# A change to a kernel

A Trainium2 kernel in Tile. Each change is traced through the code before it is run; then its result is given, and at the end why.

## The inputs

From the reference program:

~~~python
D_MODEL = 1024
BATCH = 1
SEQ = 512
DEPTH = 2
N_MIXERS = 2
N_SSD = (DEPTH + 1) // 2
N_GMLP = DEPTH // 2
SSD_EXPAND = 2
SSD_INNER = SSD_EXPAND * D_MODEL
SSD_HEADDIM = 64
SSD_HEADS = SSD_INNER // SSD_HEADDIM
SSD_GROUPS = 8
SSD_STATE = 128
SSD_CONV_DIM = SSD_INNER + 2 * SSD_GROUPS * SSD_STATE
SSD_IN_DIM = 2 * SSD_INNER + 2 * SSD_GROUPS * SSD_STATE + SSD_HEADS
CONV_K = 4
CHUNK = 128
DT_MIN = 0.001
DT_MAX = 0.1
GMLP_INNER = 2 * D_MODEL
GMLP_GROUPS = 16
GMLP_GROUP_DIM = GMLP_INNER // GMLP_GROUPS
GMLP_CHUNK = 128
FFN_DIM = int(math.ceil((8 * D_MODEL / 3) / 256) * 256)
PLE_DIM = 256
RMS_EPS = 1e-6
LN_EPS = 1e-5
kernel_name = 'hybrid_ssd_gmlp_trunk'
_first_inputs = setup_inputs
_narrow_inputs = setup_inputs
~~~

The reference program's inputs, by name, type and shape:

~~~text
x: float32 [1, 512, 1024]
p: float32 [2, 1, 512, 256]
norm_mix: float32 [2, 1024]
norm_ffn: float32 [2, 1024]
ssd_w_in: float32 [1, 1024, 6176]
ssd_conv_w: float32 [1, 4, 4096]
ssd_conv_b: float32 [1, 4096]
ssd_dt_bias: float32 [1, 32]
ssd_a_log: float32 [1, 32]
ssd_d: float32 [1, 32]
ssd_norm_w: float32 [1, 2048]
ssd_w_out: float32 [1, 2048, 1024]
gmlp_w_in: float32 [1, 1024, 4096]
gmlp_b_in: float32 [1, 4096]
gmlp_ln_w: float32 [1, 2048]
gmlp_ln_b: float32 [1, 2048]
gmlp_w_s: float32 [1, 16, 128, 128]
gmlp_b_s: float32 [1, 16, 128]
gmlp_w_out: float32 [1, 2048, 1024]
ffn_w_gate: float32 [2, 1024, 2816]
ffn_w_up: float32 [2, 1024, 2816]
ffn_w_down: float32 [2, 2816, 1024]
ple_w_proj: float32 [2, 256, 1024]
ple_norm: float32 [2, 1024]
ple_gate_norm: float32 [2, 1024]
ple_w_gate: float32 [2, 1024, 1024]
final_norm: float32 [1024]
~~~

## The kernel

This version passes the check below.

~~~python
from contextlib import ExitStack
import concourse.bass as bass
import concourse.tile as tile
from concourse import mybir
from concourse.masks import make_identity
from concourse._compat import with_exitstack
F32 = mybir.dt.float32
F32R = mybir.dt.float32r
AF = mybir.ActivationFunctionType
ALU = mybir.AluOpType
P = 128
S = 512
DM = 1024
KD = DM // P
FF = 2816
NCH = 4
SI = 2048
RMS_EPS = 1e-6
LN_EPS = 1e-5
PRI = 400
def f32(ap):
    return ap.bitcast(F32)
class Weights:
    def __init__(self, tc, raw_pool, hl_pool, ahead=2):
        self.tc, self.nc, self.raw_pool, self.hl_pool, self.ahead = tc, tc.nc, raw_pool, hl_pool, ahead
        self.raws, self.units = [], []
        self.loaded = self.split = self.taken = 0
        self.tiles = {}
    def add(self, dmas, views):
        r = len(self.raws)
        self.raws.append([dmas, None])
        for v in views:
            self.units.append((r, v))
    def _load(self, r):
        while self.loaded <= min(r, len(self.raws) - 1):
            raw = self.raw_pool.tile([P, 2048], F32, tag="wraw", name=f"wraw{self.loaded}")
            for dst, src in self.raws[self.loaded][0]:
                self.nc.sync.dma_start(out=dst(raw), in_=src)
            self.raws[self.loaded][1] = raw
            self.loaded += 1
    def _split(self, i):
        nc = self.nc
        while self.split <= min(i, len(self.units) - 1):
            n = self.split
            r, view = self.units[n]
            self._load(r + 1)
            src = view(self.raws[r][1])
            a, b = src.shape[1], src.shape[2]
            hi = self.hl_pool.tile([P, 1024], F32R, tag="whi", name=f"whi{n}")
            lo = self.hl_pool.tile([P, 1024], F32R, tag="wlo", name=f"wlo{n}")
            hi = hi[:, : a * b].rearrange("p (a b) -> p a b", b=b)
            lo = lo[:, : a * b].rearrange("p (a b) -> p a b", b=b)
            nc.scalar.activation(hi, src, AF.Copy)
            nc.vector.tensor_tensor(lo, src, f32(hi), op=ALU.subtract)
            self.tiles[n] = (hi, lo)
            self.split += 1
    def get(self, n=1):
        i = self.taken
        with self.tc.high_priority(offset=PRI):
            self._split(i + max(n, self.ahead))
        self.taken += n
        return [self.tiles.pop(i + j) for j in range(n)]
@with_exitstack
def trunk(ctx: ExitStack, tc: tile.TileContext, x, p, norm_mix, norm_ffn, ssd_w_in, ssd_conv_w,
          ssd_conv_b, ssd_dt_bias, ssd_a_log, ssd_d, ssd_norm_w, ssd_w_out, gmlp_w_in, gmlp_b_in,
          gmlp_ln_w, gmlp_ln_b, gmlp_w_s, gmlp_b_s, gmlp_w_out, ffn_w_gate, ffn_w_up, ffn_w_down,
          ple_w_proj, ple_norm, ple_gate_norm, ple_w_gate, final_norm, out):
    nc = tc.nc
    act = nc.scalar.activation
    tt = nc.vector.tensor_tensor
    stt = nc.vector.scalar_tensor_tensor
    mm = nc.tensor.matmul
    cp = ctx.enter_context(tc.tile_pool(name="cp", bufs=1))
    hp = ctx.enter_context(tc.tile_pool(name="hp", bufs=1))
    raw_pool = ctx.enter_context(tc.tile_pool(name="wr", bufs=2))
    hl_pool = ctx.enter_context(tc.tile_pool(name="wh", bufs=3))
    wk = ctx.enter_context(tc.tile_pool(name="wk", bufs=1))
    psp = ctx.enter_context(tc.tile_pool(name="psp", bufs=8, space=bass.MemoryType.PSUM))
    names = iter(range(10**6))
    BUFS = {"zs": 4, "acc": 2, "xsT": 4, "BT": 1, "CT": 2, "Btok": 1, "xdt": 2, "xdd": 1,
            "prev": 1, "x3": 1, "rhi": 1, "rlo": 1, "lm": 2, "cbm": 1, "yt": 1, "u": 2, "sq": 2, "rs": 2}
    def work(tag, dt=F32):
        return wk.tile([P, S], dt, tag=tag, name=f"{tag}_{next(names)}", bufs=BUFS[tag])
    def slot(tag, dt=F32):
        return hp.tile([P, S], dt, tag=tag, name=f"{tag}_{next(names)}")
    sets = ["x", "g"]
    def xslot(k):
        return slot(f"{sets[0]}h{k}", F32R), slot(f"{sets[0]}l{k}", F32R)
    def gslot(k):
        return slot(f"{sets[1]}h{k}", F32R), slot(f"{sets[1]}l{k}", F32R)
    def bank():
        return psp.tile([P, S], F32, tag="ps", name=f"ps_{next(names)}")
    W = Weights(tc, raw_pool, hl_pool)
    def add_cols(src, col, kb, cols, units=None):
        v = src.rearrange("(k p) n -> p k n", p=P)
        W.add([(lambda t, kb=kb, cols=cols: t[:, : kb * cols].rearrange("p (k n) -> p k n", n=cols),
                v[:, :, col : col + cols])],
              [lambda t, kb=kb, cols=cols, m=m: t[:, : kb * cols].rearrange("p (k n) -> p k n", n=cols)
               [:, :, m * P : (m + 1) * P] for m in range(cols // P)])
    def add_proj(i):
        v = ple_w_proj[i].rearrange("(k p) n -> p k n", p=P)
        W.add([(lambda t: t.rearrange("p (k n) -> p k n", n=DM), v)],
              [lambda t, m=m: t.rearrange("p (k n) -> p k n", n=DM)[:, :, m * S : (m + 1) * S] for m in range(2)])
    def add_rows(src, row, kb):
        v = src[row * P : (row + kb) * P].rearrange("(k p) n -> p k n", p=P)
        W.add([(lambda t: t.rearrange("p (k n) -> p k n", n=DM), v)],
              [lambda t, m=m: t.rearrange("p (k n) -> p k n", n=DM)[:, :, m * S : (m + 1) * S] for m in range(2)])
    w_in0 = ssd_w_in[0]
    w_in0v = w_in0.rearrange("(k p) n -> p k n", p=P)
    def add_ffn(i):
        for part in FFN_PARTS:
            if i and part[0] == 8:
                add_proj(1)
            for j in range(part[0], part[1], 2):
                add_cols(ffn_w_gate[i], j * P, KD, 256)
                add_cols(ffn_w_up[i], j * P, KD, 256)
            kb = part[1] - part[0]
            for m in range(4):
                add_cols(ffn_w_down[i][part[0] * P : part[1] * P], m * 256, kb, 256)
    FFN_PARTS = ((0, 8), (8, 16), (16, 22))
    def add_dt():
        v128 = lambda t: t[:, :1024].rearrange("p (k n) -> p k n", n=P)
        W.add([(lambda t: v128(t)[:, :, :32], w_in0v[:, :, 6144:6176]),
               (lambda t: v128(t)[:, :, 32:], w_in0v[:, :, 6048:6144])], [v128])
    def add_group(g):
        W.add([(lambda t: t.rearrange("p (k n) -> p k n", n=256)[:, :, :P], w_in0v[:, :, 4096 + g * P : 4096 + (g + 1) * P]),
               (lambda t: t.rearrange("p (k n) -> p k n", n=256)[:, :, P:], w_in0v[:, :, 5120 + g * P : 5120 + (g + 1) * P])],
              [lambda t, m=m: t.rearrange("p (k n) -> p k n", n=256)[:, :, m * P : (m + 1) * P] for m in range(2)])
        if g == 0:
            add_dt()
        if g == 5:
            for m in range(4):
                add_cols(ssd_w_out[0][0:1024], m * 256, 8, 256)
        add_cols(w_in0, 2048 + g * 256, KD, 256)
        add_cols(w_in0, g * 256, KD, 256)
    for g in range(8):
        add_group(g)
    add_proj(0)
    for m in range(4):
        add_cols(ssd_w_out[0][1024:1792], m * 256, 6, 256)
    add_rows(ssd_w_out[0], 14, 2)
    add_ffn(0)
    for m in range(4):
        add_cols(ple_w_gate[0], m * 256, KD, 256)
    for n in range(4):
        for h2 in range(2):
            v = gmlp_w_in[0][h2 * 512 : (h2 + 1) * 512, 2048 + n * 512 : 2048 + (n + 1) * 512]
            W.add([(lambda t: t.rearrange("p (k n) -> p k n", n=512), v.rearrange("(k p) n -> p k n", p=P))],
                  [lambda t, m=m: t.rearrange("p (k n) -> p k n", n=512)[:, 2 * m : 2 * m + 2] for m in range(2)])
    for half in range(2):
        for j in range(4):
            add_cols(gmlp_w_in[0], half * 1024 + j * 256, KD, 256)
        for m in range(4):
            add_cols(gmlp_w_out[0][half * 1024 : (half + 1) * 1024], m * 256, 8, 256)
    add_ffn(1)
    for m in range(4):
        add_cols(ple_w_gate[1], m * 256, KD, 256)
    ident = cp.tile([P, P], F32, name="ident")
    make_identity(nc, ident)
    ones = cp.tile([P, P], F32, name="ones")
    nc.vector.memset(ones, 1.0)
    U = cp.tile([P, P], F32, name="U")
    nc.gpsimd.memset(U, 1.0)
    nc.gpsimd.affine_select(out=U, in_=U, pattern=[[1, P]], compare_op=ALU.is_ge, fill=0.0, base=0, channel_multiplier=-1)
    Lm = work("yt")[:, :P]
    nc.gpsimd.memset(Lm, 1.0)
    nc.gpsimd.affine_select(out=Lm, in_=Lm, pattern=[[-1, P]], compare_op=ALU.is_gt, fill=0.0, base=0, channel_multiplier=1)
    Lr = cp.tile([P, P], F32R, name="Lr")
    nc.vector.tensor_copy(Lr, Lm)
    eps6 = cp.tile([P, 1], F32, name="eps6")
    nc.vector.memset(eps6, RMS_EPS)
    eps5 = cp.tile([P, 1], F32, name="eps5")
    nc.vector.memset(eps5, LN_EPS)
    rowN, rowA, rowB, rowC = work("rlo")[:, :P], work("Btok")[:, :P], work("cbm")[:, :P], work("prev")[:, :P]
    nc.scalar.dma_start(out=rowN[:16], in_=norm_mix.rearrange("i (b q) -> (i b) q", q=P))
    x_tok = []
    for c in range(NCH):
        a, b = slot(f"gh{2 * c}"), slot(f"gh{2 * c + 1}")
        nc.sync.dma_start(out=a, in_=x[0, c * P : (c + 1) * P, :S])
        nc.sync.dma_start(out=b, in_=x[0, c * P : (c + 1) * P, S:])
        x_tok.append((a, b))
    W._load(0)
    q = nc.gpsimd
    q.dma_start(out=rowA, in_=ssd_conv_w[0].rearrange("j (b q) -> (j b) q", q=P))
    nc.vector.memset(rowB[:32], 0.0)
    for dst, src in (((16, 32), norm_ffn.rearrange("i (b q) -> (i b) q", q=P)),
                     ((32, 64), ssd_conv_b[0].rearrange("(b q) -> b q", q=P)),
                     ((64, 80), ssd_norm_w[0].rearrange("(b q) -> b q", q=P)),
                     ((80, 96), ple_norm.rearrange("i (b q) -> (i b) q", q=P)),
                     ((112, 128), ple_gate_norm.rearrange("i (b q) -> (i b) q", q=P))):
        q.dma_start(out=rowB[dst[0] : dst[1]], in_=src)
    d2 = cp.tile([P, 2], F32, name="d2")
    q.dma_start(out=d2[96:112], in_=ssd_d[0].rearrange("(b h) -> b h", h=2))
    nc.gpsimd.tensor_copy(rowB[96:112].rearrange("b (h e) -> b h e", e=64),
                          d2[96:112].unsqueeze(2).to_broadcast([16, 2, 64]))
    dtb = cp.tile([P, 32], F32, name="dtb")
    alog = cp.tile([P, 32], F32, name="alog")
    q.dma_start(out=dtb, in_=ssd_dt_bias.partition_broadcast(P).rearrange("q o h -> q (o h)"))
    q.dma_start(out=alog, in_=ssd_a_log.partition_broadcast(P).rearrange("q o h -> q (o h)"))
    for dst, src in (((0, 8), final_norm.rearrange("(b q) -> b q", q=P)),
                     ((8, 24), gmlp_b_in[0, 0:2048].rearrange("(b q) -> b q", q=P)),
                     ((24, 40), gmlp_ln_w[0].rearrange("(b q) -> b q", q=P)),
                     ((40, 56), gmlp_ln_b[0].rearrange("(b q) -> b q", q=P))):
        q.dma_start(out=rowC[dst[0] : dst[1]], in_=src)
    p_tok = [None, None]
    def load_p(i):
        t = [slot("e6"), slot("e7")]
        for j in range(2):
            nc.gpsimd.dma_start(
                out=t[j].rearrange("q (c d) -> q c d", d=256),
                in_=p[i, 0, j * 256 : (j + 1) * 256].rearrange("(c q) d -> q c d", q=P))
        p_tok[i] = t
    def tr(ps, src):
        nc.tensor.transpose(ps, src, ident)
    pcols = cp.tile([P, 4, P], F32, name="pcols")
    def mm3(ps, wh, wl, xh, xl, start, stop):
        mm(ps, wl, xh, start=start, stop=False)
        mm(ps, wh, xl, start=False, stop=False)
        mm(ps, wh, xh, start=False, stop=stop)
    def split(src, hi, lo):
        act(hi, src, AF.Copy)
        tt(lo, src, f32(hi), op=ALU.subtract)
    def rstd_bcast(ps, eps):
        rs = work("rs")
        act(rs, ps, AF.Sqrt, bias=eps)
        nc.vector.reciprocal(rs, rs)
        return rs
    def ple_embed(i, spare):
        load_ps = bank()
        ph, pl = [], []
        for kb in range(2):
            ps = bank() if kb else load_ps
            for c in range(NCH):
                tr(ps[:, c * P : (c + 1) * P], p_tok[i][c // 2][:, (c % 2) * 256 + kb * P : (c % 2) * 256 + (kb + 1) * P])
            t = work("acc")
            nc.vector.tensor_copy(t, ps)
            h_, l_ = spare()
            split(t, h_, l_)
            ph.append(h_)
            pl.append(l_)
        E, accum = [], None
        for m2 in range(2):
            (wh, wl), = W.get()
            for mi in range(4):
                m = m2 * 4 + mi
                ps = bank()
                for k in range(2):
                    mm3(ps, wh[:, k, mi * P : (mi + 1) * P], wl[:, k, mi * P : (mi + 1) * P], ph[k], pl[k], k == 0, k == 1)
                e = slot(f"e{m}")
                act(e, ps, AF.Identity, scale=pcol(80 + i * 8 + m))
                accum = sq_accum(ps, accum, m)
                E.append(e)
        def finish():
            rs = stat(accum, eps6)
            for m in range(8):
                nc.gpsimd.tensor_tensor(E[m], E[m], rs, op=ALU.mult)
        return E, finish
    def sq_accum(src, accum, k, scale=1.0 / 32):
        sq = work("sq")
        act(sq, src, AF.Square, scale=scale)
        if accum is None:
            return sq
        nc.gpsimd.tensor_tensor(sq, sq, accum, op=ALU.add)
        return sq
    def stat(accum, eps):
        ps = bank()
        mm(ps, ones, accum, start=True, stop=True)
        return rstd_bcast(ps, eps)
    def pcol(n):
        return pcols[:, 1, n : n + 1]
    def pcolC(n):
        return pcols[:, 2, n : n + 1]
    def pcolN(n):
        return pcols[:, 3, n : n + 1]
    def to_columns(j, rows, n):
        ps = bank()
        nc.tensor.transpose(ps[:, :n], rows[:n], ident[:n, :n])
        nc.vector.tensor_copy(pcols[:, j, :n], ps[:, :n])
    H = [None] * KD
    Xh, Xl = [None] * KD, [None] * KD
    ss = cp.tile([P, NCH], F32, name="ss")
    ss2 = cp.tile([P, NCH, 2], F32, name="ss2")
    for c in range(NCH):
        for hf in range(2):
            dump = work("u")
            act(dump, x_tok[c][hf], AF.Square, scale=1.0 / 32, accum_out=ss2[:, c, hf : hf + 1])
    tt(ss, ss2[:, :, 0], ss2[:, :, 1], op=ALU.add)
    rtok = cp.tile([P, NCH], F32, name="rtok")
    act(rtok, ss, AF.Sqrt, bias=eps6)
    nc.vector.reciprocal(rtok, rtok)
    diag = work("xdd")
    for c in range(NCH):
        nc.vector.tensor_scalar_mul(diag[:, c * P : (c + 1) * P], ident, rtok[:, c : c + 1])
    ps = bank()
    mm(ps, ones, diag, start=True, stop=True)
    rs = work("rs")
    act(rs, ps, AF.Copy)
    to_columns(3, rowN, 16)
    for k in range(KD):
        ps = bank()
        for c in range(NCH):
            tr(ps[:, c * P : (c + 1) * P], x_tok[c][k // 4][:, (k % 4) * P : (k % 4 + 1) * P])
        H[k] = slot(f"h{k}")
        act(H[k], ps, AF.Copy)
        t = work("acc")
        stt(t, H[k], pcolN(k), rs, op0=ALU.mult, op1=ALU.mult)
        Xh[k], Xl[k] = xslot(k)
        act(Xh[k], t, AF.Copy)
        (nc.gpsimd if k % 2 else nc.vector).tensor_tensor(Xl[k], t, f32(Xh[k]), op=ALU.subtract)
    to_columns(0, rowA, P)
    to_columns(1, rowB, P)
    to_columns(2, rowC, 56)
    class Norm:
        def __init__(self, col, tok=None, swap=False):
            self.col, self.tok, self.accum, self.rs = col, tok, None, None
            if swap:
                nonlocal Xh, Xl
                Xh, Xl = [None] * KD, [None] * KD
                sets.reverse()
        def block(self, k):
            w = self.col(k)
            Xh[k], Xl[k] = xslot(k)
            act(Xh[k], H[k], AF.Identity, scale=w)
            stt(Xl[k], H[k], w, f32(Xh[k]), op0=ALU.mult, op1=ALU.subtract)
            self.accum = sq_accum(H[k], self.accum, k)
        def rstd(self):
            if self.rs is None:
                if self.tok is not None:
                    rstd_tok(self.accum, self.tok)
                self.rs = stat(self.accum, eps6)
            return self.rs
    def rstd_tok(accum, dst):
        ps = bank()
        for c in range(NCH):
            mm(ps[:, 2 * c : 2 * c + 2], accum[:, c * P : (c + 1) * P], ones[:, :2], start=True, stop=True)
        act(dst.rearrange("q c o -> q (c o)"), ps[:, : 2 * NCH], AF.Sqrt, bias=eps6)
        nc.vector.reciprocal(dst, dst)
    def gemm(n, KB, hi, lo, evac, outer=0, before=None):
        m = 0
        while m < n:
            cnt = outer if m == 0 and outer > 1 else 1
            us = W.get(cnt)
            if before is not None:
                before()
            pss = [bank() for _ in range(cnt)]
            for k in range(KB):
                for (wh, wl), ps in zip(us, pss):
                    mm3(ps, wh[:, k], wl[:, k], hi[k], lo[k], k == 0, k == KB - 1)
            for ps in pss:
                evac(m, ps)
                m += 1
    def conv_silu(b, ps, dst):
        a = work("acc")
        act(a, ps, AF.Identity, scale=pcols[:, 0, 96 + b : 97 + b], bias=pcol(32 + b))
        for j in (2, 1, 0):
            d = 3 - j
            stt(a[:, d:], ps[:, : S - d], pcols[:, 0, j * 32 + b : j * 32 + b + 1], a[:, d:], op0=ALU.mult, op1=ALU.add)
        act(dst, a, AF.Silu)
    GH, GL = [None] * KD, [None] * KD
    grp = {}
    def in_proj(g):
        d = {"xs": [], "zs": []}
        grp[g] = d
        def bc(m, ps):
            t = work("CT" if m else "BT")
            conv_silu((24 if m else 16) + g, ps, t)
            d["C" if m else "B"] = t
        def xs(m, ps):
            t = work("xsT")
            conv_silu(2 * g + m, ps, t)
            d["xs"].append(t)
        def z(m, ps):
            t = work("zs")
            act(t, ps, AF.Silu)
            d["zs"].append(t)
        return bc, xs, z
    def hb(t, g, c0, c1):
        return t[:, c0:c1, 4 * g : 4 * g + 4].unsqueeze(3).to_broadcast([P, c1 - c0, 4, 64])
    def v3(t):
        return t.rearrange("q (h e) -> q h e", e=64)
    def v4(t):
        return t.rearrange("q (c h e) -> q c h e", h=4, e=64)
    def hc(t, g, c, n=64):
        return t[:, c, 4 * g : 4 * g + 4].unsqueeze(2).to_broadcast([P, 4, n])
    def ssd(g):
        d = grp.pop(g)
        BT, CT, xsT, zs = d["B"], d["C"], d["xs"], d["zs"]
        sl = [slice(c * P, (c + 1) * P) for c in range(NCH)]
        segs = {}
        def seg(c):
            rh, rl = work("rhi", F32R), work("rlo", F32R)
            for r, src in ((rl, dal), (rh, dah)):
                nc.gpsimd.tensor_tensor(r.rearrange("q (h l) -> q h l", l=P), U.unsqueeze(1).to_broadcast([P, 4, P]),
                                        hc(src, g, c, P), op=ALU.mult)
            ps = bank()
            mm(ps, Lr, rl, start=True, stop=False)
            mm(ps, Lr, rh, start=False, stop=True)
            lm = work("lm")
            act(lm, ps, AF.Exp)
            l3 = lm.rearrange("q (h l) -> q h l", l=P)
            tt(l3, l3, cbm[:, sl[c]].unsqueeze(1).to_broadcast([P, 4, P]), op=ALU.mult)
            segs[c] = lm
        def y(c, yt):
            lm = segs.pop(c)
            psy = bank()
            for hh in range(4):
                mm(psy[:, hh * 64 : (hh + 1) * 64], lm[:, hh * P : (hh + 1) * P],
                   xdt[c // 2][:, (c % 2) * 256 + hh * 64 : (c % 2) * 256 + (hh + 1) * 64], start=True, stop=True)
            if c == 0:
                nc.vector.tensor_copy(yt, psy[:, :256])
            else:
                mm(psy[:, 256:], CT[:, sl[c]], prev[c - 1], start=True, stop=True)
                tt(v3(yt), v3(psy[:, 256:]), hc(ecs, g, c), op=ALU.mult)
                tt(yt, yt, psy[:, :256], op=ALU.add)
        us = []
        def tail(c2, yt):
            ps = bank()
            for cc in range(2):
                for b in range(2):
                    tr(ps[:, b * 256 + cc * P : b * 256 + (cc + 1) * P], yt[:, cc * 256 + b * P : cc * 256 + (b + 1) * P])
            for b in range(2):
                if c2 == 0:
                    us.append(work("u"))
                o = us[b][:, c2 * 256 : (c2 + 1) * 256]
                stt(o, xsT[b][:, c2 * 256 : (c2 + 1) * 256], pcol(96 + 2 * g + b), ps[:, b * 256 : (b + 1) * 256],
                    op0=ALU.mult, op1=ALU.add)
                tt(o, o, zs[b][:, c2 * 256 : (c2 + 1) * 256], op=ALU.mult)
        ps = bank()
        for c in range(NCH):
            mm(ps[:, sl[c]], BT[:, sl[c]], CT[:, sl[c]], start=True, stop=True)
        cbm = work("cbm")
        tt(cbm.rearrange("q (c l) -> q c l", l=P), ps.rearrange("q (c l) -> q c l", l=P),
           U.unsqueeze(1).to_broadcast([P, NCH, P]), op=ALU.mult)
        ps = bank()
        for c in range(NCH):
            tr(ps[:, sl[c]], BT[:, sl[c]])
        Btok = work("Btok")
        act(Btok, ps, AF.Copy)
        xdt = []
        for c2 in range(2):
            ps = bank()
            for cc in range(2):
                for b in range(2):
                    tr(ps[:, cc * 256 + b * P : cc * 256 + (b + 1) * P], xsT[b][:, sl[2 * c2 + cc]])
            t = work("xdt")
            tt(v4(t), v4(ps), hb(dt, g, 2 * c2, 2 * c2 + 2), op=ALU.mult)
            xdt.append(t)
        x01, p01, x3 = work("xdd"), work("prev"), work("x3")
        nc.gpsimd.tensor_tensor(v4(x01), v4(xdt[0]), hb(dec, g, 0, 2), op=ALU.mult)
        nc.gpsimd.tensor_tensor(v3(x3[:, :256]), v3(xdt[1][:, :256]), hc(dec, g, 2), op=ALU.mult)
        xdd = [x01[:, :256], x01[:, 256:], x3[:, :256]]
        prev = [p01[:, :256], p01[:, 256:], x3[:, 256:]]
        yield
        seg(0)
        seg(1)
        yield
        pst = [bank(), bank()]
        for c in range(3):
            mm(pst[c // 2][:, (c % 2) * 256 : (c % 2 + 1) * 256], Btok[:, sl[c]], xdd[c], start=True, stop=True)
        nc.vector.tensor_copy(prev[0], pst[0][:, :256])
        for c in (1, 2):
            nc.gpsimd.tensor_tensor(v3(prev[c]), v3(prev[c - 1]), hc(cd, g, c), op=ALU.mult)
            tt(prev[c], prev[c], pst[c // 2][:, (c % 2) * 256 : (c % 2 + 1) * 256], op=ALU.add)
        yt = work("yt")
        y(0, yt[:, :256])
        seg(2)
        yield
        y(1, yt[:, 256:])
        seg(3)
        yield
        tail(0, yt)
        yt = work("yt")
        y(2, yt[:, :256])
        yield
        y(3, yt[:, 256:])
        yield
        tail(1, yt)
        accum = sq_accum(us[1], sq_accum(us[0], None, 0, scale=1.0 / 16), 1, scale=1.0 / 16)
        yield
        rs = stat(accum, eps5)
        for b in range(2):
            k = 2 * (g % 4) + b
            GH[k], GL[k] = gslot(k)
            stt(us[b], us[b], pcol(64 + 2 * g + b), rs, op0=ALU.mult, op1=ALU.mult)
            split(us[b], GH[k], GL[k])
    def add_h(m, ps):
        tt(H[m], H[m], ps, op=ALU.add)
    bc, xs, z = in_proj(0)
    gemm(2, KD, Xh, Xl, bc, outer=2)
    dtT = work("lm")
    gemm(1, KD, Xh, Xl, lambda m, ps: nc.vector.tensor_copy(dtT[:32], ps[:32]))
    ps_dt = bank()
    for c in range(NCH):
        nc.tensor.transpose(ps_dt[:, c * 32 : (c + 1) * 32], dtT[:32, c * P : (c + 1) * P], ident[:32, :32])
    def ct(name):
        return cp.tile([P, NCH, 32], F32, name=name)
    tmp = work("xdd").rearrange("q (n c h) -> q n c h", c=NCH, h=32)
    v, e_, s_, s2 = (tmp[:, n] for n in range(4))
    dt, da = ct("dt"), ct("da")
    tt(v, ps_dt[:, :P].rearrange("q (c h) -> q c h", h=32), dtb.unsqueeze(1).to_broadcast([P, NCH, 32]), op=ALU.add)
    act(s_, v, AF.Abs)
    act(e_, s_, AF.Exp, scale=-1.0)
    nc.vector.tensor_scalar_add(s_, e_, 2.0)
    nc.vector.reciprocal(s_, s_)
    tt(s_, s_, e_, op=ALU.mult)
    tt(s2, s_, s_, op=ALU.mult)
    nc.vector.tensor_scalar(dt, s2, 2.0 / 17, 2.0 / 15, op0=ALU.mult, op1=ALU.add)
    for n in (13, 11, 9, 7, 5, 3, 1):
        tt(dt, dt, s2, op=ALU.mult)
        nc.vector.tensor_scalar_add(dt, dt, 2.0 / n)
    tt(dt, dt, s_, op=ALU.mult)
    stt(dt, v, 0.0, dt, op0=ALU.max, op1=ALU.add)
    act(alog, alog, AF.Exp)
    stt(da, dt, -1.0, alog.unsqueeze(1).to_broadcast([P, NCH, 32]), op0=ALU.mult, op1=ALU.mult)
    dal = cp.tile([P, NCH, 32], F32, name="dal")
    dar = cp.tile([P, NCH, 32], F32R, name="dar")
    act(dar, da, AF.Copy)
    dah = f32(dar)
    tt(dal, da, dah, op=ALU.subtract)
    gemm(2, KD, Xh, Xl, xs)
    ecs, dec, cd = ct("ecs"), ct("dec"), ct("cd")
    ps = bank()
    daf = da.rearrange("q c h -> q (c h)")
    for j, mat in enumerate((U, f32(Lr), ones)):
        mm(ps[:, j * P : (j + 1) * P], mat, daf, start=True, stop=True)
    for j, dst in enumerate((ecs, dec, cd)):
        act(dst.rearrange("q c h -> q (c h)"), ps[:, j * P : (j + 1) * P], AF.Exp)
    load_p(0)
    running = []
    def step():
        for gen in list(running):
            try:
                next(gen)
            except StopIteration:
                running.remove(gen)
    for g in range(8):
        if g:
            bc, xs, z = in_proj(g)
            gemm(2, KD, Xh, Xl, bc, before=step)
            if g == 5:
                gemm(8, 8, GH, GL, add_h)
            gemm(2, KD, Xh, Xl, xs, before=step)
        gemm(1, KD, Xh, Xl, z, before=step)
        running.append(ssd(g))
        gemm(1, KD, Xh, Xl, lambda m, ps: z(1, ps), before=step)
    step()
    ks = iter(range(2))
    E, finish = ple_embed(0, lambda: xslot(next(ks)))
    gemm(1, 6, GH, GL, add_h, before=step)
    finish()
    gemm(7, 6, GH, GL, lambda m, ps: add_h(m + 1, ps), before=step)
    assert not running
    def last_rows(after):
        for m2 in range(2):
            (wh, wl), = W.get()
            for mi in range(4):
                m = m2 * 4 + mi
                ps = bank()
                for k in range(2):
                    mm3(ps, wh[:, k, mi * P : (mi + 1) * P], wl[:, k, mi * P : (mi + 1) * P], GH[6 + k], GL[6 + k], k == 0, k == 1)
                add_h(m, ps)
                after(m)
    nf = Norm(lambda k: pcol(16 + k))
    last_rows(nf.block)
    def ffn(norm, after, embed=None):
        for pi, (b0, b1) in enumerate(FFN_PARTS):
            finish = None
            if pi == 1 and embed is not None:
                E[:], finish = embed()
            for j in range(b0, b1, 2):
                if j > b0 and finish is not None:
                    finish()
                    finish = None
                gate = [None, None]
                def on_gate(m, ps):
                    rs = norm.rstd()
                    a = work("acc")
                    tt(a, ps, rs, op=ALU.mult)
                    s = work("zs")
                    act(s, a, AF.Silu)
                    nc.gpsimd.tensor_tensor(s, s, rs, op=ALU.mult)
                    gate[m] = s
                def on_up(m, ps):
                    k = j - b0 + m
                    t = work("xsT")
                    tt(t, ps, gate[m], op=ALU.mult)
                    GH[k], GL[k] = gslot(k)
                    split(t, GH[k], GL[k])
                gemm(2, KD, Xh, Xl, on_gate, outer=2 if j == 0 else 0)
                gemm(2, KD, Xh, Xl, on_up)
            def on_down(m, ps, last=pi == 2):
                add_h(m, ps)
                if last:
                    after(m)
            gemm(8, b1 - b0, GH, GL, on_down, outer=2)
    def ple_gate(norm, xh, xl, E, after):
        def on(m, ps):
            a = work("acc")
            tt(a, ps, norm.rstd(), op=ALU.mult)
            s = work("zs")
            act(s, a, AF.Sigmoid)
            nc.gpsimd.tensor_tensor(s, s, E[m], op=ALU.mult)
            tt(H[m], H[m], s, op=ALU.add)
            after(m)
        gemm(8, KD, xh, xl, on, outer=2)
    npg = Norm(lambda k: pcol(112 + k))
    ffn(nf, npg.block)
    xh, xl = Xh, Xl
    rtok1 = cp.tile([P, NCH, 2], F32, name="rtok1")
    nm1 = Norm(lambda k: pcolN(8 + k), tok=rtok1, swap=True)
    ple_gate(npg, xh, xl, E, nm1.block)
    bsb = [work("prev"), work("CT"), work("lm"), work("lm")]
    for j in range(4):
        nc.scalar.dma_start(out=bsb[j].rearrange("q (g t) -> q g t", t=P),
                            in_=gmlp_b_s[0, 4 * j : 4 * j + 4].partition_broadcast(P))
    binb = [work("xdt"), work("xdt"), work("xdd"), work("x3")]
    for j in range(4):
        nc.scalar.dma_start(out=binb[j], in_=gmlp_b_in[0, 2048 + j * S : 2048 + (j + 1) * S].partition_broadcast(P))
    wsT = [work("rhi"), work("rlo"), work("cbm"), work("Btok")]
    for j in range(4):
        w = work("zs")
        nc.scalar.dma_start(out=w.rearrange("t (g s) -> t g s", s=P), in_=gmlp_w_s[0, 4 * j : 4 * j + 4].rearrange("g t s -> t g s"))
        ps = bank()
        for gg in range(4):
            tr(ps[:, gg * P : (gg + 1) * P], w[:, gg * P : (gg + 1) * P])
        tt(wsT[j].rearrange("s (g t) -> s g t", t=P), ps.rearrange("s (g t) -> s g t", t=P),
           U.unsqueeze(1).to_broadcast([P, 4, P]), op=ALU.mult)
        ps = bank()
        mm(ps, ones, wsT[j], start=True, stop=True)
        for gg in range(4):
            sl = slice(gg * P, (gg + 1) * P)
            stt(bsb[j][:, sl], ps[:, sl], pcolC(40 + 4 * j + gg), bsb[j][:, sl], op0=ALU.mult, op1=ALU.add)
    V = [[None] * 4 for _ in range(NCH)]
    stats = cp.tile([P, NCH, 4, 6], F32, name="stats")
    mv = cp.tile([P, NCH, 2], F32, name="mv")
    for n in range(4):
        pss = [bank() for _ in range(NCH)]
        for kk in range(4):
            (wh, wl), = W.get()
            for k2 in range(2):
                k = 2 * kk + k2
                for c in range(NCH):
                    sl = slice(c * P, (c + 1) * P)
                    mm3(pss[c], Xh[k][:, sl], Xl[k][:, sl], wh[:, k2], wl[:, k2], k == 0, k == KD - 1)
        rs = nm1.rstd()
        for c in range(NCH):
            t = work("acc")
            stt(t, pss[c], rtok1[:, c, 0:1], binb[n], op0=ALU.mult, op1=ALU.add)
            V[c][n] = slot(f"e{4 * n + c}") if n < 2 else work("zs" if n == 2 else "xsT")
            act(V[c][n], t, AF.Gelu)
            nc.vector.bn_stats(stats[:, c, n], V[c][n])
    for c in range(NCH):
        nc.vector.bn_aggr(mv[:, c], stats[:, c].rearrange("q a b -> q (a b)"))
    sd = cp.tile([P, NCH], F32, name="sd")
    act(sd, mv[:, :, 1], AF.Sqrt, bias=eps5)
    nc.vector.reciprocal(sd, sd)
    for n in range(4):
        for c in range(NCH):
            nc.vector.tensor_scalar(V[c][n], V[c][n], mv[:, c, 0:1], sd[:, c : c + 1], op0=ALU.subtract, op1=ALU.mult)
    nf1 = Norm(lambda k: pcol(24 + k))
    for half in range(2):
        def on_u(m, ps):
            g = half * 8 + m
            j, gg = g // 4, g % 4
            a = work("acc")
            tt(a, ps, rs, op=ALU.mult)
            uu = work("u")
            act(uu, a, AF.Gelu, bias=pcolC(8 + g))
            pm = bank()
            for c in range(NCH):
                mm(pm[:, c * P : (c + 1) * P], V[c][j][:, gg * P : (gg + 1) * P], wsT[j][:, gg * P : (gg + 1) * P], start=True, stop=True)
            mx = work("BT" if m % 2 else "CT")
            stt(mx.rearrange("d (c t) -> d c t", t=P), pm.rearrange("d (c t) -> d c t", t=P), pcolC(24 + g),
                bsb[j][:, gg * P : (gg + 1) * P].unsqueeze(1).to_broadcast([P, NCH, P]), op0=ALU.mult, op1=ALU.add)
            nc.gpsimd.tensor_tensor(mx, mx, uu, op=ALU.mult)
            GH[m], GL[m] = gslot(m)
            split(mx, GH[m], GL[m])
        gemm(8, KD, Xh, Xl, on_u)
        def on_out(m, ps):
            add_h(m, ps)
            if half:
                nf1.block(m)
        gemm(8, 8, GH, GL, on_out, outer=2)
    npg1 = Norm(lambda k: pcol(120 + k))
    load_p(1)
    ffn(nf1, npg1.block, lambda: ple_embed(1, lambda: (work("lm", F32R), work("xdt", F32R))))
    fin = {"accum": None}
    HW = [None] * KD
    def last(m):
        fin["accum"] = sq_accum(H[m], fin["accum"], m)
        HW[m] = slot(f"xl{m}")
        act(HW[m], H[m], AF.Identity, scale=pcolC(m))
    ple_gate(npg1, Xh, Xl, E, last)
    rtok2 = cp.tile([P, NCH, 2], F32, name="rtok2")
    rstd_tok(fin["accum"], rtok2)
    for c in range(NCH):
        for hf in range(2):
            ps = bank() if hf else bank()
            for kk in range(4):
                tr(ps[:, kk * P : (kk + 1) * P], HW[4 * hf + kk][:, c * P : (c + 1) * P])
            o = slot(f"xh{2 * c + hf}")
            if hf:
                act(o, ps, AF.Identity, scale=rtok2[:, c, 0:1])
            else:
                nc.vector.tensor_scalar_mul(o, ps, rtok2[:, c, 0:1])
            (nc.sync if hf else nc.scalar).dma_start(out=out[0, c * P : (c + 1) * P, hf * S : (hf + 1) * S], in_=o)
_INS = ['x', 'p', 'norm_mix', 'norm_ffn', 'ssd_w_in', 'ssd_conv_w', 'ssd_conv_b', 'ssd_dt_bias',
        'ssd_a_log', 'ssd_d', 'ssd_norm_w', 'ssd_w_out', 'gmlp_w_in', 'gmlp_b_in', 'gmlp_ln_w',
        'gmlp_ln_b', 'gmlp_w_s', 'gmlp_b_s', 'gmlp_w_out', 'ffn_w_gate', 'ffn_w_up', 'ffn_w_down',
        'ple_w_proj', 'ple_norm', 'ple_gate_norm', 'ple_w_gate', 'final_norm']
_OUTS = [((1, 512, 1024), 'float32')]
def kernel(**inputs):
    import numpy as _np
    import concourse.bacc as _bacc
    import concourse.tile as _tile
    from concourse import mybir as _mybir
    from concourse.bass_utils import run_bass_kernel_spmd as _run
    nc = _bacc.Bacc("TRN2", target_bir_lowering=False, num_devices=1)
    arrays, args = {}, []
    for name in _INS:
        a = _np.ascontiguousarray(inputs[name])
        arrays[f"in_{name}_dram"] = a
        args.append(nc.dram_tensor(f"in_{name}_dram", a.shape, _mybir.dt.from_np(a.dtype), kind="ExternalInput").ap())
    for i, (shape, dtype) in enumerate(_OUTS):
        dt = _mybir.dt.from_np(_np.dtype(dtype))
        args.append(nc.dram_tensor(f"out_{i}_dram", shape, dt, kind="ExternalOutput").ap())
    with _tile.TileContext(nc) as tc:
        trunk(tc, *args)
    r = _run(nc, [arrays], core_ids=[0])
    got = tuple(r.results[0][f"out_{i}_dram"] for i in range(len(_OUTS)))
    return got[0]
~~~

## The check

Each version is built for the chip and then run in the instruction-level simulator with its race detector on. The run must end, and the outputs must be finite and agree with the reference within bounds. A version can fail by a data race, a semaphore race, a deadlock, NaN or inf, wrong values, a read of memory that it has not written, or a refusal by the build. The simulator fills memory that was never written with NaN and refuses most reads of bytes that still belong to an earlier tile. Tile gives a tile its slot at its first write; tiles of one tag take their slots in the order in which the code first writes them, while other ready work may be reordered; a deadlock over slots is found when the kernel is built.

## Change 1, to the kernel above

~~~diff
--- before.py
+++ after.py
@@ -135,9 +135,9 @@
         add_cols(w_in0, g * 256, KD, 256)
     for g in range(8):
         add_group(g)
-    add_proj(0)
     for m in range(4):
         add_cols(ssd_w_out[0][1024:1792], m * 256, 6, 256)
+    add_proj(0)
     add_rows(ssd_w_out[0], 14, 2)
     add_ffn(0)
     for m in range(4):
@@ -225,19 +225,16 @@
         act(rs, ps, AF.Sqrt, bias=eps)
         nc.vector.reciprocal(rs, rs)
         return rs
-    def ple_embed(i, spare):
-        load_ps = bank()
-        ph, pl = [], []
+    def embed_p(i, spare):
         for kb in range(2):
-            ps = bank() if kb else load_ps
+            ps = bank()
             for c in range(NCH):
                 tr(ps[:, c * P : (c + 1) * P], p_tok[i][c // 2][:, (c % 2) * 256 + kb * P : (c % 2) * 256 + (kb + 1) * P])
             t = work("acc")
             nc.vector.tensor_copy(t, ps)
-            h_, l_ = spare()
-            split(t, h_, l_)
-            ph.append(h_)
-            pl.append(l_)
+            split(t, *spare[kb])
+    def ple_embed(i, spare):
+        (ph, pl) = zip(*spare)
         E, accum = [], None
         for m2 in range(2):
             (wh, wl), = W.get()
@@ -247,8 +244,14 @@
                 for k in range(2):
                     mm3(ps, wh[:, k, mi * P : (mi + 1) * P], wl[:, k, mi * P : (mi + 1) * P], ph[k], pl[k], k == 0, k == 1)
                 e = slot(f"e{m}")
-                act(e, ps, AF.Identity, scale=pcol(80 + i * 8 + m))
-                accum = sq_accum(ps, accum, m)
+                nc.vector.tensor_scalar_mul(e, ps, pcol(80 + i * 8 + m))
+                if accum is None:
+                    accum = work("yt")
+                    act(accum, ps, AF.Square, scale=1.0 / 32)
+                else:
+                    sq = work("sq")
+                    act(sq, ps, AF.Square, scale=1.0 / 32)
+                    nc.gpsimd.tensor_tensor(accum, accum, sq, op=ALU.add)
                 E.append(e)
         def finish():
             rs = stat(accum, eps6)
@@ -540,34 +543,41 @@
             if g == 5:
                 gemm(8, 8, GH, GL, add_h)
             gemm(2, KD, Xh, Xl, xs, before=step)
+        if g == 7:
+            running.append(ssd(g))
         gemm(1, KD, Xh, Xl, z, before=step)
-        running.append(ssd(g))
+        if g < 7:
+            running.append(ssd(g))
         gemm(1, KD, Xh, Xl, lambda m, ps: z(1, ps), before=step)
+    spare = [xslot(k) for k in range(2)]
+    embed_p(0, spare)
+    gemm(8, 6, GH, GL, add_h, outer=2, before=step)
     step()
-    ks = iter(range(2))
-    E, finish = ple_embed(0, lambda: xslot(next(ks)))
-    gemm(1, 6, GH, GL, add_h, before=step)
-    finish()
-    gemm(7, 6, GH, GL, lambda m, ps: add_h(m + 1, ps), before=step)
+    E, finish_e = ple_embed(0, spare)
     assert not running
-    def last_rows(after):
-        for m2 in range(2):
-            (wh, wl), = W.get()
-            for mi in range(4):
-                m = m2 * 4 + mi
-                ps = bank()
-                for k in range(2):
-                    mm3(ps, wh[:, k, mi * P : (mi + 1) * P], wl[:, k, mi * P : (mi + 1) * P], GH[6 + k], GL[6 + k], k == 0, k == 1)
-                add_h(m, ps)
-                after(m)
     nf = Norm(lambda k: pcol(16 + k))
-    last_rows(nf.block)
-    def ffn(norm, after, embed=None):
+    for m2 in range(2):
+        (wh, wl), = W.get()
+        pss = [bank() for _ in range(4)]
+        for mi, ps in enumerate(pss):
+            sl = slice(mi * P, (mi + 1) * P)
+            for k in range(2):
+                mm3(ps, wh[:, k, sl], wl[:, k, sl], GH[6 + k], GL[6 + k], k == 0, k == 1)
+        for mi, ps in enumerate(pss):
+            add_h(4 * m2 + mi, ps)
+            nf.block(4 * m2 + mi)
+    def ffn(norm, after, embed=False, early=None):
         for pi, (b0, b1) in enumerate(FFN_PARTS):
             finish = None
-            if pi == 1 and embed is not None:
-                E[:], finish = embed()
+            if pi == 1 and embed:
+                E[:], finish = ple_embed(1, spare)
+            if pi == 0 and embed:
+                spare = [(work("lm", F32R), work("xdt", F32R)) for _ in range(2)]
+                embed_p(1, spare)
             for j in range(b0, b1, 2):
+                if j > b0 and early is not None:
+                    early()
+                    early = None
                 if j > b0 and finish is not None:
                     finish()
                     finish = None
@@ -604,7 +614,7 @@
             after(m)
         gemm(8, KD, xh, xl, on, outer=2)
     npg = Norm(lambda k: pcol(112 + k))
-    ffn(nf, npg.block)
+    ffn(nf, npg.block, early=finish_e)
     xh, xl = Xh, Xl
     rtok1 = cp.tile([P, NCH, 2], F32, name="rtok1")
     nm1 = Norm(lambda k: pcolN(8 + k), tok=rtok1, swap=True)
@@ -683,7 +693,7 @@
         gemm(8, 8, GH, GL, on_out, outer=2)
     npg1 = Norm(lambda k: pcol(120 + k))
     load_p(1)
-    ffn(nf1, npg1.block, lambda: ple_embed(1, lambda: (work("lm", F32R), work("xdt", F32R))))
+    ffn(nf1, npg1.block, True)
     fin = {"accum": None}
     HW = [None] * KD
     def last(m):
~~~

### Trace

1. The hunks in order.
- `add_proj(0)` moves behind the four `add_cols(ssd_w_out[0][1024:1792], ...)` calls. This touches the weight stream and tags `wraw`, `whi`, `wlo`.
- `ple_embed` splits into `embed_p` (transposes of `p`, tags `ps`, `acc`, two given pairs) and `ple_embed` (matmuls, tags `e0`..`e7`, `sq`). The running sum moves to `yt`, and the scaling goes from `act` to `nc.vector.tensor_scalar_mul`.
- `ssd(7)` joins `running` one gemm earlier. The 8-column gemm becomes one call with `outer=2`. `embed_p(0, spare)` stands before it and `ple_embed(0, spare)` after it.
- `last_rows` becomes an inline loop with four banks per weight unit.
- `ffn` gains `early` and a flag `embed`. It builds `spare` from `lm` and `xdt` at `pi == 0`.
- The two `ffn` calls follow suit.

2. Does the weight stream still match consumption? The new add order after group 7 is 4 raws with 2 units each (8 units), then proj (2), then rows 14 and 15 (2), then the FFN. Consumption is `gemm(8, 6, ...)`, which takes `get(2)` and six `get(1)` for 8 units; then `ple_embed` takes 2 and the row loop takes 2. The shapes agree: [P,6,128], then [P,2,512] twice over. The second FFN still adds `add_proj(1)` at part 8, and `ple_embed(1, spare)` runs at `pi == 1` before any gate gemm. The orders match.

3. Can the `hl_pool` of 3 slots block? At `get(2)` with taken = i, `_split(i + 2)` needs units i, i+1 and i+2. Unit i+2 takes the slot of i-1, whose matmuls were written earlier. The next `get(1)` at i+2 splits up to i+4, reusing i and i+1, both already consumed by the two-bank loop. No split waits for a matmul that comes after it.

4. Step counts of the generators. `ssd` has 7 yields, so 8 `next` calls finish it. For g = 6: call 1 comes at its second z gemm, calls 2 and 3 at bc of g = 7, 4 and 5 at xs, 6 at the first z, 7 at the second z, and 8 at the first `before()` of `gemm(8, 6)`. For g = 7: call 1 at the first z, 2 at the second z, then 3 to 9 available from the seven trips of `gemm(8, 6)`. Call 8 falls at m = 6. `assert not running` holds.

5. Does `gemm(8, 6)` read `GH[4]`, `GH[5]` before group 6 writes them? `k = 2 * (g % 4) + b` gives 4 and 5 for g = 6, set in call 8. In `gemm`, `before()` runs ahead of the loop that evaluates `hi[k]`, so the new tiles are the ones picked up. `GH[6]`, `GH[7]` come from group 7's call 8, before the row loop. The question closes with `if before is not None: before()`.

6. Group 7 begins before its own z exists. Call 1 takes `zs = d["zs"]`, a reference to the list; `z` appends to the same `d` through its closure. The first read is `zs[b]` in `tail(0, yt)`, call 5, at m = 3 of `gemm(8, 6)`. Both entries are there by then.

7. Do groups 6 and 7 collide in single-buffer tags now that they overlap one step more? In the shared step, `list(running)` puts group 6 first: its call 6 is `y(3, ...)`, the last reader of `xdt`, `prev[2]` (which lies in `x3`) and `CT`. Group 7's call 1 then writes `cbm`, `Btok`, `xdt`, `xdd`, `prev`, `x3`; `cbm` was last read in `seg(3)` at call 4. Group 7's call 2 takes two `lm`, after all of group 6's were popped. Group 6's last `yt` is read in call 7 (`tail(1)`), and group 7's first `yt` is written in call 3, one step later. `u` is last read by group 6 at call 8 and first rewritten at group 7's call 5. `zs` and `xsT` hold 2 + 2 of 4 slots. Every old reader precedes the new writer in code, so Tile has a release to wait for.

8. `spare = [xslot(k) for k in range(2)]` reuses `xh0`, `xl0`, `xh1`, `xl1`. The last readers of the old tiles are the z gemms, written before `embed_p`. The lists `Xh`, `Xl` are not altered by it. The next writers of these tags are `nf.block(0)` and `nf.block(1)`, after all of `ple_embed`'s matmuls. Source `p_tok[0]` sits in `e6`, `e7`; `embed_p` reads it before `ple_embed` writes `e6`. Two `acc` suffice, as each is consumed by its `split`.

9. The new sum in `yt`: m = 0 writes it whole by `act(accum, ps, AF.Square, scale=1.0 / 32)`. Trips 1 to 7 add an `sq` in place on GpSimd with SBUF operands only, which fits the Trainium skill's PSUM page, that GpSimd cannot touch PSUM. The PSUM reads are by ScalarE and VectorE, and the bank is shared between those two readers. That page warns that such simultaneous reads collide; Tile's language rules serialize a same-bank pair within a tensor. `yt` has one slot; between `ple_embed(0)` and `finish_e` no other `work("yt")` is written. For i = 1 the same holds up to its `finish`.

10. `finish_e` runs at `pi == 0`, j = 2. `nf.rstd()` ran at j = 0, so `rs` holds nf's and this one: 2 slots. The later `npg.rstd()` needs a slot after the last use of nf's `rs`, in FFN part 3. `E` is scaled before `ple_gate` reads it. `nf.accum` lives in `sq`, consumed at the first gate, and nothing takes `sq` until then. For the second FFN, `ple_embed(1)` uses `sq` at `pi == 1`, after nf1's sum was read and before `npg1.block` starts in part 3.

11. `spare` inside `ffn` is local. Could `pi == 1` read it unset? `pi == 0` assigns it under the same flag. The tags are `lm` x2 and `xdt` x2: the previous holders are `bsb[2:]` and `binb[0:2]`, whose readers are all in the gMLP code before. Besides the pairs, FFN part 1 takes of the `work` tags only `acc`, `zs`, `xsT` and `rs`, so the pairs survive to `pi == 1`.

12. Banks: the row loop opens 4 of 8. Each has its own accumulation group with `k == 0` start, so no group's clear reaches another; `add_h` frees them and `block` takes none. Every bank of the row loop is evacuated without needing a later bank. `tensor_scalar_mul` takes a PSUM tensor and a [P,1] SBUF scalar, which is legal. No new tag is added, so space does not grow.

13. Weighing: no fault was met. The riskiest access is `hi[4]`, `hi[5]` at the head of `gemm(8, 6, ...)`, closed by `before()` running first and delivering group 6's eighth call on exactly that trip. Second is the long-lived `yt` sum, closed by the absence of another writer before `finish_e`. The forecast is that it passes.

Verdict before the run: it passes the check (chance of passing: 90 in 100).

### Result

The version passed the check.

## Why change 1 passed

A near version deadlocked:

~~~text
DeadlockException: Deadlock detected!
Tile sq_634_3928 (needed by I-3929, InstActivation from kernel.py::257) is waiting for a slot of tag 'sq' of pool 'wk' (bufs=2); all of that tag's slots are held by sq_626_3893, sq_630_3914.
Tile whi74_4137 (needed by I-4139, InstActivation from kernel.py::53) is waiting for a slot of tag 'whi' of pool 'wh' (bufs=3); all of that tag's slots are held by whi71_4027, whi72_4096, whi73_4102.
Tile wraw39_4185 (needed by I-4186, InstDMACopy from kernel.py::38) is waiting for a slot of tag 'wraw' of pool 'wr' (bufs=2); all of that tag's slots are held by wraw37_4025, wraw38_4100.
[cut]
~~~

From that version to this one:

~~~diff
--- before.py
+++ after.py
@@ -246,5 +246,11 @@
                 e = slot(f"e{m}")
                 nc.vector.tensor_scalar_mul(e, ps, pcol(80 + i * 8 + m))
-                accum = sq_accum(ps, accum, m)
+                if accum is None:
+                    accum = work("yt")
+                    act(accum, ps, AF.Square, scale=1.0 / 32)
+                else:
+                    sq = work("sq")
+                    act(sq, ps, AF.Square, scale=1.0 / 32)
+                    nc.gpsimd.tensor_tensor(accum, accum, sq, op=ALU.add)
                 E.append(e)
         def finish():
@@ -550,16 +556,15 @@
     E, finish_e = ple_embed(0, spare)
     assert not running
-    def last_rows(after):
-        for m2 in range(2):
-            (wh, wl), = W.get()
-            for mi in range(4):
-                m = m2 * 4 + mi
-                ps = bank()
-                for k in range(2):
-                    mm3(ps, wh[:, k, mi * P : (mi + 1) * P], wl[:, k, mi * P : (mi + 1) * P], GH[6 + k], GL[6 + k], k == 0, k == 1)
-                add_h(m, ps)
-                after(m)
     nf = Norm(lambda k: pcol(16 + k))
-    last_rows(nf.block)
+    for m2 in range(2):
+        (wh, wl), = W.get()
+        pss = [bank() for _ in range(4)]
+        for mi, ps in enumerate(pss):
+            sl = slice(mi * P, (mi + 1) * P)
+            for k in range(2):
+                mm3(ps, wh[:, k, sl], wl[:, k, sl], GH[6 + k], GL[6 + k], k == 0, k == 1)
+        for mi, ps in enumerate(pss):
+            add_h(4 * m2 + mi, ps)
+            nf.block(4 * m2 + mi)
     def ffn(norm, after, embed=False, early=None):
         for pi, (b0, b1) in enumerate(FFN_PARTS):
~~~

The most fragile point is that `finish_e` is delayed until FFN part 1, j = 2, so the embedding's sum must stay alive through the row loop. `sq` has 2 slots. In `sq_accum` each new `sq` is taken while the previous one is still to be added.

In the near version `accum = sq_accum(ps, accum, m)` left that sum in `sq`. `nf.block(0)` took the second slot, and `nf.block(1)` needed a third. The first is freed only by `stat(accum, eps6)` in `finish`, which lies behind the first gate and up gemms, and those need `nf.rstd()` over all eight blocks.

The message fits: `sq_634` waits on `sq_626` and `sq_630`. The names step by four, which is one bank, two x slots and one `sq` per row block, so likely 626 is the embedding's last sum, 630 is block 0 and 634 is block 1. `whi74` and `wraw39` are likely stuck behind it.

`accum = work("yt")` prevents this. Each `sq` there is dead after its add, and no other `yt` is written before `finish_e`. The rule comes from the code's `BUFS` and the message. The four-bank row loop does not change the `sq` count; hunk 1 without hunk 2 is not run.

On a chip. No chip run of this version is shown, and a pass in the simulator leaves that open.

The trace in hindsight. The forecast was right. Steps 9 and 10 decided it: `yt` has no other writer up to `finish_e`, and `nf.accum` is used at the first gate. One detail of step 7 is false, without harm: group 7's call 1 only asks for `prev`, which is first written in call 3 by `nc.vector.tensor_copy(prev[0], pst[0][:, :256])`. The recounts hold: 8 units for `gemm(8, 6)`, 8 calls per generator, group 7's eighth call at m = 6.

The main risk was only half closed. Step 13 ranks `hi[4]`, `hi[5]` first and the `yt` sum second. No step counts `sq` across the row loop: one slot for the old running sum and one for the new, which leaves none for an embedding sum. That count is why the sum sits in `yt`. The pass settles the build and the simulator's order for the overlapped groups. No step rested on left-out lines.

To carry over. When the final use of a running sum is moved later, count the slots of its tag over everything written in between: a chain that takes a new tile before releasing the old needs two slots to itself, and a sum left waiting in the same tag can block the very work that leads to its reader.
